# A change to a kernel

A Trainium2 kernel in Tile. Each change is traced through the code before it is run; then its result is given, and at the end why.

## The inputs

From the reference program:

~~~python
D_MODEL = 1024
BATCH = 1
SEQ = 256
DEPTH = 2
N_MIXERS = 4
ALPHA = (2 * DEPTH) ** 0.25
BETA = (8 * DEPTH) ** -0.25
LN_EPS = 1e-5
ML_HEADS = 4
ML_DV = D_MODEL // ML_HEADS
ML_DK = ML_DV // 2
ML_CHUNK = 64
ML_IN = 2 * ML_HEADS * ML_DK + 2 * D_MODEL + 4 * ML_HEADS
GLA_HEADS = 4
GLA_DK = D_MODEL // 2 // GLA_HEADS
GLA_DV = D_MODEL // GLA_HEADS
GLA_RANK = 16
GLA_TAU = 16.0
GLA_CHUNK = 32
GLA_IN = 2 * GLA_HEADS * GLA_DK + 2 * D_MODEL + 2 * GLA_RANK
LRU_WIDTH = D_MODEL
LRU_BLOCKS = 4
LRU_BW = LRU_WIDTH // LRU_BLOCKS
CONV_WIDTH = 4
LRU_C = 8.0
LRU_IN = 2 * LRU_WIDTH
MLA_HEADS = 8
MLA_NOPE = 128
MLA_ROPE = 64
MLA_DV = 128
MLA_Q_RANK = 384
MLA_KV_RANK = 256
MLA_IN = MLA_Q_RANK + MLA_KV_RANK + MLA_ROPE
ROPE_THETA = 10000.0
Q_BLOCK = 128
N_EXPERTS = 16
EXPERT_FF = 1024
CAPACITY_FACTOR = 2
N_MLSTM = (DEPTH - 0 + N_MIXERS - 1) // N_MIXERS
N_GLA = (DEPTH - 1 + N_MIXERS - 1) // N_MIXERS
N_LRU = (DEPTH - 2 + N_MIXERS - 1) // N_MIXERS
HEAD_DIM = 64
def setup_inputs(seed=0):
    out = dict(first_inputs(seed))
    for name, value in second_inputs(seed + 1).items():
        if name != "x":
            out[name + "_2"] = value
    for name, value in third_inputs(seed + 2).items():
        if name != "x":
            out[name + "_3"] = value
    return out
def setup_inputs(seed=0):
    import zlib
    import numpy as np
    out = dict(_drawn_inputs(seed))
    spreads = {}
    factors = {'mlstm_norm_g': 3.41,
     'gla_norm_g': 3.893,
     'l0_norm_g_2': 4.005,
     'l0_nsa_gate_b_2': 5.298,
     'l0_cmp_pe_k_2': 8.0,
     'mem_norm_g_2': 8.0,
     'pool_scale_3': 2.822,
     'c_w_in_3': 5.794,
     'c_w_out_3': 5.714,
     'rel_bias_3': 8.0,
     'final_norm_3': 2.789}
    for name, (base, spread) in spreads.items():
        noise = np.random.default_rng([zlib.crc32(name.encode()), seed]).standard_normal(out[name].shape)
        drawn = base * np.exp(spread * noise) if base else spread * noise
        out[name] = jnp.asarray(drawn.astype(out[name].dtype))
    for name, factor in factors.items():
        out[name] = (out[name] * factor).astype(out[name].dtype)
    return out
~~~

## The kernel

This version passes the check below. Parts that the changes do not touch are left out, as marked.

~~~python
import math
from contextlib import ExitStack
import numpy as np
import concourse.bass as bass
import concourse.tile as tile
from concourse import mybir
from concourse._compat import with_exitstack
import concourse._compat as _compat
def _quiet(msg, *args, **kwargs):
    kwargs.pop("level", None)
_compat.warn_once_per_call_stack = _quiet
_compat.log.warn_once_per_call_stack = _quiet
try:
    bass.log.warn_once_per_call_stack = _quiet
# ... lines 15 to 21 left out
OP = mybir.AluOpType
AX = mybir.AxisListType
PSUM = bass.MemoryType.PSUM
D = 1024
T = 256
P = 128
NT = 2
ALPHA = 4.0 ** 0.25
NEG = -1.0e30
def _consts():
# ... lines 32 to 47 left out
    c["c_slot"] = np.broadcast_to(np.arange(1, 33, dtype=np.float32)[None], (P, 32)).copy()
    wl = np.zeros((P, 2, 6, 2, 64), np.float32)
    pm = np.zeros((P, 7, P), np.float32)
    u, x = i[:, None], i[None, :]
    for l in range(7):
        w = 64 >> l
# ... lines 54 to 67 stand in the diff
    c["c_neg256"] = n256
    c["c_inv"] = np.broadcast_to((1.0 / 10000.0 ** (np.arange(0, 64, 2, dtype=np.float32) / 64)).astype(np.float32), (P, 32)).copy()
    c["c_rinv"] = (1.0 / 10000.0 ** np.linspace(0.0, 1.0, P, dtype=np.float32)).astype(np.float32)[:, None]
    t = np.arange(T).reshape(NT, P).T
    ok = (np.arange(16) * 16 + 31 <= t[:, :, None]) & (np.arange(16) < 15)
    c["c_cmp"] = np.stack([np.where(ok, 0.0, NEG), ok], 1).astype(np.float32)
    c["c_bd"] = (i[:, None] // 16 == np.arange(8)[None]).astype(np.float32)
    dec = np.zeros((P, 4, T), np.float64)
    s_, t_ = i[:, None], np.arange(T)[None]
# ... lines 77 to 80 left out
    band = np.zeros((2, P, 4, T), np.float64)
# ... lines 82 to 95 left out
class Net:
    def __init__(self, ctx, tc, a):
# ... lines 98 to 106 left out
        self.ps = pool("ps", 8, space=PSUM)
# ... lines 108 to 111 left out
        self.ident = self.const.tile([P, P], F32, name="ident")
        nc.scalar.dma_start(self.ident, a["c_ident"])
        self.tri = self.const.tile([P, 3, P], F32, name="tri")
# ... lines 115 to 120 left out
        nc.vector.tensor_scalar(self.al, self.ident, ALPHA, None, op0=OP.mult)
# ... lines 122 to 127 left out
        for w, kt, c0, n in jobs:
# ... lines 129 to 147 left out
            l = self.split_p.tile([P, 1024], F32R, tag="wl", name="wl")
# ... lines 149 to 161 left out
    def back(self, *gens):
        self.bg.extend(gens)
    def pump(self, n=1):
        for _ in range(n):
            while self.bg:
                try:
                    next(self.bg[0])
                    break
                except StopIteration:
                    self.bg.pop(0)
    def drain(self):
        while self.bg:
            self.pump()
    def bank(self, shape, dt=F32):
        return self.ps.tile(shape, dt, tag="ps", name="ps")
    def dense(self, xT, kt, n, evac):
        nc = self.nc
        xh, xl = xT
        ps = [self.bank([P, 512])[:, :n] for _ in range(NT)]
        k0 = 0
        while k0 < kt:
            m, wh, wl = self.piece(n)
            for k in range(m):
                kk = k0 + k
                for t in range(NT):
                    s = slice(t * P, (t + 1) * P)
                    nc.tensor.matmul(ps[t], xh[:, kk, s], wh[:, k], start=kk == 0, stop=False)
                    nc.tensor.matmul(ps[t], xh[:, kk, s], wl[:, k], start=False, stop=False)
                    nc.tensor.matmul(ps[t], xl[:, kk, s], wh[:, k], start=False, stop=kk == kt - 1)
            k0 += m
            if k0 == kt:
                for t in range(NT):
                    evac(t, ps[t])
            yield
# ... lines 196 to 199 left out
        ps = [self.bank([P, 2, T]) for _ in range(0, nt, 2)]
# ... lines 201 to 219 left out
        ps = self.bank([n, T])
# ... lines 221 to 234 left out
        ps = [[self.bank([P, 512]) for _ in range(2)] for _ in range(NT)]
# ... lines 236 to 253 left out
                            nc.tensor.matmul(o["ps"][t][c], y[:, j + k, s], wt[:, k, cs], start=f, stop=l)
# ... lines 255 to 263 left out
                    nc.vector.scalar_tensor_tensor(x[:, t, s], x[:, t, s], xs, o["ps"][t][c], op0=OP.mult, op1=OP.add)
                else:
                    nc.vector.scalar_tensor_tensor(x[:, t, s], o["ps"][t][c], ys, x[:, t, s], op0=OP.mult, op1=OP.add)
    def bcast(self, ap, n, tag="bc"):
        t = self.bc.tile([P, n], F32, tag=tag, name=tag)
        self.nc.gpsimd.dma_start(t, bass.AP(tensor=ap.tensor, offset=ap.offset, ap=[[0, P], [1, n]]))
        return t
    def rsqrt(self, v, shape, eps, scale=1.0, pool=None):
# ... lines 272 to 274 left out
        nc.vector.tensor_scalar(s, v, scale, eps, op0=OP.mult, op1=OP.add)
# ... lines 276 to 278 left out
        for _ in range(3):
# ... lines 280 to 284 left out
        return tuple(self.xtp.tile([P, 8, T], F32R, tag=t, name=t) for t in ("xTh", "xTl"))
    def yT_tiles(self, pool, kt, bufs=2):
        return tuple(pool.tile([P, kt, T], F32R, tag=t, name=t, bufs=bufs) for t in ("yTh", "yTl"))
    def to_T(self, src, w, dst, gain=None, bias=None, raw=None):
# ... lines 289 to 329 left out
    def normalize(self, src):
        nc, x = self.nc, self.x
        mu, r, nmr = self.moments(src)
        for c in range(2):
            s = slice(c * 512, (c + 1) * 512)
            last = nc.vector.tensor_scalar(x[:, 0, s], src(0, c), mu[:, :1], r[:, :1], op0=OP.subtract, op1=OP.mult)
# ... lines 336 to 346 left out
        nc.scalar.activation(e, e, AF.Exp, scale=-1.0)
        nc.scalar.activation(e, e, AF.Ln, bias=1.0)
# ... lines 349 to 352 left out
    def mlstm(self):
        nc, a, x = self.nc, self.a, self.x
        H, DK, DV = 4, 128, 256
        tri = self.tri
        with self.tc.tile_pool(name="ml", bufs=1) as po, self.tc.tile_pool(name="mlr", bufs=1, side="right") as pr:
# ... lines 358 to 361 left out
            nc.scalar.dma_start(gb, bass.AP(tensor=ap.tensor, offset=ap.offset, ap=[[0, P], [1, 16]]))
            ng = self.bcast(a["mlstm_norm_g"], D)
            xT = self.xT_tiles()
            self.to_T(x, D, xT)
            gt = po.tile([P, NT, 2, 2, H], F32, name="gt")
            gT = po.tile([16, T], F32, name="gT")
            qT = po.tile([P, H, T], F32, name="qT")
            kT = po.tile([P, H, T], F32, name="kT")
            sg = pr.tile([P, NT, D], F32, name="sg")
# ... lines 371 to 377 stand in the diff
                    nc.scalar.activation(sg[:, t, s], ps, AF.Sigmoid)
                    nc.gpsimd.tensor_tensor(sg[:, t, s], sg[:, t, s], ng[:, s], op=OP.mult)
                return ev
            self.back(self.dense_S(xT, 8, 16, lambda ps: nc.vector.tensor_copy(gT, ps)),
                      self.dense_T(xT, 8, 512, lambda j, ps: nc.vector.tensor_copy(kT[:, j:j + 2], ps)),
                      self.dense_T(xT, 8, 512, lambda j, ps: nc.scalar.activation(qT[:, j:j + 2], ps, AF.Copy, scale=DK ** -0.5)),
                      self.dense(xT, 8, 512, ev_v(0)), self.dense(xT, 8, 512, ev_v(1)),
                      self.dense(xT, 8, 512, ev_o(0)), self.dense(xT, 8, 512, ev_o(1)))
# ... lines 386 to 394 left out
            prep = self.prepare(pr)
# ... lines 396 to 425 left out
            pm = self.bank([P, NT, 2, H])
            for d in range(2):
                for t in range(NT):
                    nc.tensor.transpose(pm[:, t, d], M[d][:, t * P:(t + 1) * P], self.ident[:4, :4])
            lim = po.tile([P, NT, 2, H], F32, name="lim")
            nc.vector.tensor_tensor(lim, pm, B, op=OP.add)
            nc.scalar.activation(lim, lim, AF.Exp, scale=-1.0)
# ... lines 433 to 439 stand in the diff
                for t in range(NT):
                    o, r = (pe[0][:, :256], M[0]) if t == 0 else (pe[0][:, 256:], M[0][:, 128:])
# ... lines 442 to 447 left out
                nc.scalar.activation(E[h % 2][:, 0, :256], pe[0][:, :256], AF.Exp, bias=av[:, 0, 0, h:h + 1])
# ... lines 449 to 458 left out
                self.pump(2)
            for h in range(H):
# ... lines 461 to 486 stand in the diff
    def heads_out(self, hh, mv, sg, H, DV):
        nc = self.nc
        r = self.rsqrt(mv[:, :, :, 1], [P, NT, H], 1e-5)
        op = self.out_begin(8, residual=True)
        full = self.xT_tiles()
        for h in range(H + 1):
            if h < H:
                s = slice(h * DV, (h + 1) * DV)
                for t in range(NT):
# ... lines 496 to 501 stand in the diff
            if h:
                self.pump(2)
        self.drain()
# ... lines 505 to 515 left out
    def gla(self):
        nc, a, x = self.nc, self.a, self.x
        H, DK, DV = 4, 128, 256
        with self.tc.tile_pool(name="gl", bufs=1) as po, self.tc.tile_pool(name="glr", bufs=1, side="right") as pr:
            wl = po.tile([P, 2, 6, P], F32R, name="wl")
            nc.gpsimd.dma_start(wl, a["c_gla"])
            wt = po.tile([P, 6, P], F32R, name="wt")
# ... lines 523 to 525 left out
            sg = pr.tile([P, NT, D], F32, name="sg")
# ... lines 527 to 534 left out
            la = [po.tile([P, NT, 2, 512], F32R, name=f"la{i}") for i in range(2)]
            qk = [po.tile([P, 16, P], F32, name=f"qk{i}") for i in range(2)]
# ... lines 537 to 571 left out
            for t in range(NT):
                nc.vector.scalar_tensor_tensor(f[:, t], f[:, t], 0.0, e[:, t], op0=OP.min, op1=OP.subtract)
                nc.scalar.activation(la[0][:, t], f[:, t], AF.Copy)
                nc.vector.tensor_tensor(la[1][:, t], f[:, t], la[0][:, t], op=OP.subtract)
                self.pump(2)
            mv = pr.tile([P, NT, H, 2], F32, name="mv")
            def decays(h, t, qk):
                hs = slice(h * DK, (h + 1) * DK)
                kw = dict(skip_group_check=True)
# ... lines 581 to 606 stand in the diff
                mul(nc.gpsimd, qk[:, 1:12:2], k_, 6)
                mul(nc.vector, qk[:, 12:14], q_, 2)
                mul(nc.gpsimd, qk[:, 14:15], k_, 1)
            def scores(h, t, qk, S):
# ... lines 611 to 619 left out
            def values(h, S):
                pn = self.bank([P, NT, DV])
# ... lines 622 to 625 left out
                for t in range(NT):
                    hs = hx[:, t, h * DV:(h + 1) * DV]
# ... lines 628 to 630 left out
            for h in range(H):
# ... lines 632 to 640 left out
                pc = self.bank([P, 2, P])
                nc.tensor.matmul(pc[:, 0], qk0[:, 14], qk1[:, 13], start=True, stop=True)
# ... lines 643 to 651 stand in the diff
        E, CAP, EX = 16, 32, 7
        with self.tc.tile_pool(name="moex", bufs=1, reuse_waits="tile") as px, \
                self.tc.tile_pool(name="moey", bufs=1, reuse_waits="tile") as py_, \
                self.tc.tile_pool(name="moe", bufs=1, reuse_waits="tile") as po:
# ... lines 656 to 687 left out
            wr, cs, rb = self.router[i]
            xf = self.xT_tiles()[0].bitcast(F32)
            for j in range(0, 8, 2):
                pt = self.bank([P, 2, T])
# ... lines 692 to 708 left out
            mx = po.tile([P, NT], F32, name="mx")
# ... lines 710 to 861 left out
            self.drain()
# ... lines 863 to 896 left out
    def rstd(self, src, p):
        nc = self.nc
        s2 = self.sm.tile([P, NT, 2], F32, tag="s2", name="s2")
        self.sum_sq(src, s2)
        ss = self.sm.tile([P, NT], F32, tag="ss", name="ss")
        nc.vector.tensor_tensor(ss, s2[:, :, 0], s2[:, :, 1], op=OP.add)
        r = p.tile([P, NT], F32, tag="rstd", name="rstd")
        nc.vector.tensor_copy(r, self.rsqrt(ss, [P, NT], 1e-6, 1.0 / D))
        return r
    def prep(self):
        with self.tc.tile_pool(name="prep", bufs=1) as p:
# ... lines 908 to 912 left out
        at = 0
# ... lines 914 to 927 left out
        nc.sync.dma_start(pj, bass.AP(tensor=pos.tensor, offset=pos.offset, ap=[[0, P], [1, T]]))
# ... lines 929 to 934 left out
        pt = self.bank([P, 18, 8])
# ... lines 936 to 947 left out
        src = scr[:, :]
# ... lines 949 to 952 left out
        self.stack = self.const.tile([P, 16], F32, name="stack")
# ... lines 954 to 976 left out
        self.rope = self.sin_cos(p, ang, [P, NT, 32], "er")
# ... lines 978 to 1006 left out
        xT = self.xT_tiles()
        self.to_T(self.x, D, xT, gain=self.gains[:, i])
# ... lines 1009 to 1012 left out
        pr = self.bank([P, NT, P])
# ... lines 1014 to 1022 left out
    def weave(self, gen, n=1):
        for _ in gen:
            self.pump(n)
    def attend(self, p2, n, q_of, k_of, v_of, done, causal=True, mask=None, bias=None):
# ... lines 1027 to 1035 left out
        mx = [p2.tile([P, 8], F32, tag="at_mx", name="at_mx", bufs=4) for _ in range(NT)]
        kw = dict(skip_group_check=True)
# ... lines 1038 to 1070 left out
        def value(i):
            t, wd, hs = groups[i]
# ... lines 1073 to 1095 left out
    def even(self):
        nc, a = self.nc, self.a
        with self.tc.tile_pool(name="ev", bufs=1) as po, self.tc.tile_pool(name="ev2", bufs=2) as p2:
# ... lines 1099 to 1107 left out
            for j, nm in enumerate("kkv"):
# ... lines 1109 to 1113 left out
            xT = self.xT_tiles()
            sz = po.tile([P, NT, 1280], F32, name="sz")
# ... lines 1116 to 1126 stand in the diff
                tm = p2.tile([P, 512], F32, tag="rot", name="rot")[:, :nh * 64].rearrange("p (h a d) -> p h a d", a=2, d=32)
                cb = cos[:, t][:, None, None, :].to_broadcast([P, nh, 2, 32])
                sb = sin[:, t][:, None, :].to_broadcast([P, nh, 32])
# ... lines 1130 to 1132 left out
                nc.gpsimd.tensor_tensor(o[:, :, 0], o[:, :, 0], tm[:, :, 0], op=OP.subtract)
                nc.gpsimd.tensor_tensor(o[:, :, 1], o[:, :, 1], tm[:, :, 1], op=OP.add)
            def turned(o, src, scale=1.0):
                nt = o.shape[1]
                for j in range(0, nt, 2):
                    pt = self.bank([P, 2, T])
# ... lines 1139 to 1142 left out
            def rotated():
                tmp = p2.tile([P, NT, 512], F32, tag="rq", name="rq")
                return tmp, self.dense(xT, 8, 512, lambda t, ps: rot(tmp[:, t], ps, t, 8))
            def turn_later(o, tmp, scale=1.0):
                return self.later(lambda: turned(o, lambda t, j: tmp[:, t, j * P:(j + 1) * P], scale))
# ... lines 1148 to 1150 left out
            nvw = po.tile([P, NT, P], F32, name="nvw")
            gates = po.tile([P, NT, 24], F32, name="gates")
# ... lines 1153 to 1160 stand in the diff
                for i in range(2):
                    nc.scalar.activation(kcvc[:, t, 1, :, i], ps[:, 128:256].rearrange("p (g d) -> p g d", g=2), AF.Copy, scale=rt)
                dup(kdup[:, t, 0], t, ps[:, 256:384])
                nc.scalar.activation(nvs[:, t], ps[:, 384:512], AF.Copy, scale=rt)
            def ev2(t, ps):
                dup(kdup[:, t, 1], t, ps[:, :128])
                nc.scalar.activation(nvw[:, t], ps[:, 128:256], AF.Copy, scale=r[:, t:t + 1])
                nc.vector.scalar_tensor_tensor(gates[:, t], ps[:, 256:280], r[:, t:t + 1], gb, op0=OP.mult, op1=OP.add)
            ksT, kwT = (po.tile([P, 2, T], F32, tag=n, name=n) for n in ("ksT", "kwT"))
            nqT, mqT = (po.tile([P, 4, T], F32, name=n) for n in ("nqT", "mqT"))
            def ev_z(y0, n):
                return lambda t, ps: nc.scalar.activation(sz[:, t, y0:y0 + n], ps, AF.Copy, scale=r[:, t:t + 1])
            def ev_e(t, ps):
# ... lines 1174 to 1180 stand in the diff
                pt = self.bank([P, 2, T])
                for g in range(2):
                    for t in range(NT):
                        nc.tensor.transpose(pt[:, g, t * P:(t + 1) * P], kcvc[:, t, j, g].rearrange("p a d -> p (a d)"), self.ident)
                for i in range(2):
                    s = slice(64 * i, 64 * i + 64)
                    for g in range(2):
                        src = pt[s, g]
                        nc.vector.tensor_copy(bl[s, j, :, g, :15], bass.AP(tensor=src.tensor, offset=src.offset + i,
                                                                            ap=[src.ap[0], [2, 16], [16, 15]]))
            pp = self.bank([P, 2, 16])
            for j in range(2):
# ... lines 1193 to 1199 stand in the diff
                for l in range(16):
                    nc.tensor.matmul(ph, w1[:, j, l], bl[:, j, l], start=l == 0, stop=l == 15)
                hb = p2.tile([64, 2, 16], F32, tag="hb", name="hb")
                nc.vector.tensor_copy(hb, ph)
                hd = po.tile([64, 2, 16], F32, name=f"hid{j}")
                nc.vector.memset(hd, 0.0)
# ... lines 1206 to 1224 stand in the diff
            kcT = po.tile([P, 2, 16], F32, name="kcT")
            pk = self.bank([P, 2, 16])
# ... lines 1227 to 1238 left out
            def compressed():
# ... lines 1240 to 1244 left out
                sc = po.tile([P, NT, 8, 16], F32, name="sc")
# ... lines 1246 to 1248 left out
                mx = po.tile([P, NT, 8], F32, name="cmx")
# ... lines 1250 to 1258 left out
                pt = self.bank([P, NT, P])
# ... lines 1260 to 1264 left out
                for t in range(NT):
                    pc = self.bank([P, 8, 64])
# ... lines 1267 to 1289 left out
            self.drain()
# ... lines 1291 to 1295 left out
            for k in range(0, 10, 2):
                yT = tuple(q[:, k % 8:k % 8 + 2] for q in full)
                self.to_T(y[:, :, k * P:(k + 2) * P], 2 * P, yT)
                self.drain()
                self.back(self.out_feed(op, yT, 2))
            self.drain()
# ... lines 1302 to 1309 left out
    def odd(self):
        nc, a = self.nc, self.a
        H, DV = 4, 512
        with self.tc.tile_pool(name="od", bufs=1) as po, self.tc.tile_pool(name="od2", bufs=2) as p2:
# ... lines 1314 to 1400 left out
            self.drain()
# ... lines 1402 to 1408 left out
            for h in range(H):
                values(h)
                self.drain()
# ... lines 1412 to 1427 left out
            yT = turn(3)
            self.back(self.out_feed(op, yT, 4))
            self.drain()
# ... lines 1431 to 1444 left out
        xT = self.xT_tiles()
        self.to_T(x, D, xT, gain=self.gains[:, 18])
# ... lines 1447 to 1458 left out
    def ffn(self, which, layer):
        nc = self.nc
        with self.tc.tile_pool(name="ff", bufs=1) as po, self.tc.tile_pool(name="ff2", bufs=2) as p2:
# ... lines 1462 to 1470 left out
            def turn(g, m):
                hT = tuple(q[:, :m // P] for q in self.yT_tiles(p2, 4))
                self.to_T(g, m, hT)
# ... lines 1474 to 1479 stand in the diff
                if prev:
                    self.pump(2)
# ... lines 1482 to 1487 stand in the diff
                    self.back(self.out_feed(op, hT, prev[1] // P))
                    if i == last:
                        self.pump(2)
                        hT = turn(g, m)
                        self.back(self.out_feed(op, hT, m // P))
                    self.drain()
                prev = (g, m)
            self.out_end(op, 1.0, 0.5)
# ... lines 1496 to 1521 stand in the diff
                def ev(j, ps):
                    Rb = R[:, None, :].to_broadcast([P, 2, T])
                    s = sg[:, c + j:c + j + 2]
# ... lines 1525 to 1528 left out
            def ev_val(c):
                return lambda j, ps: nc.vector.tensor_tensor(z[:, c + j:c + j + 2, 32:], ps, sg[:, c + j:c + j + 2], op=OP.mult)
            self.back(self.dense_T(xT, 8, 256, ev_gate(0)), self.dense_T(xT, 8, 256, ev_val(0)),
                      self.dense_T(xT, 8, 256, ev_gate(2)), self.dense_T(xT, 8, 256, ev_val(2)),
# ... lines 1533 to 1584 stand in the diff
            for c in range(4):
                nc.tensor.matmul(pm, ones, o[:, c], start=c == 0, stop=c == 3)
            self.pump(1)
# ... lines 1588 to 1594 stand in the diff
                nc.tensor.matmul(pv, ones, sq[:, c], start=c == 0, stop=c == 3)
            self.drain()
            rr = self.rsqrt(pv, [P, T], 1e-6, 1.0 / 512, po)
            for c in range(4):
                nc.vector.tensor_tensor(o[:, c], o[:, c], rr, op=OP.mult)
                nc.scalar.activation(o[:, c], o[:, c], AF.Silu, scale=cw[:, c, 32:33], bias=cw[:, c, 33:34])
                nc.scalar.activation(yT[0][:, 4 + c], o[:, c], AF.Copy)
                nc.vector.tensor_tensor(yT[1][:, 4 + c], o[:, c], yT[0][:, 4 + c], op=OP.subtract)
# ... lines 1603 to 1608 stand in the diff
                  (wo[:512], 4, 0, D), (wo[512:], 4, 0, D))
    def dsa(self):
        nc, a = self.nc, self.a
        with self.tc.tile_pool(name="ds", bufs=1) as po, self.tc.tile_pool(name="ds2", bufs=2) as p2:
# ... lines 1613 to 1615 left out
            bias = po.tile([P, 16, T], F32, name="bias")
            dst = self.t5[:, :]
# ... lines 1618 to 1652 left out
            def indexer():
                sc = []
# ... lines 1655 to 1701 left out
            self.drain()
# ... lines 1703 to 1710 left out
            self.drain()
# ... lines 1712 to 1714 left out
            self.drain()
# ... lines 1716 to 1766 left out
~~~

## The check

Each version is built for the chip and then run in the instruction-level simulator with its race detector on. The run must end, and the outputs must be finite and agree with the reference within bounds. A version can fail by a data race, a semaphore race, a deadlock, NaN or inf, wrong values, a read of memory that it has not written, or a refusal by the build. The simulator fills memory that was never written with NaN and refuses most reads of bytes that still belong to an earlier tile. Tile gives a tile its slot at its first write; tiles of one tag take their slots in the order in which the code first writes them, while other ready work may be reordered; a deadlock over slots is found when the kernel is built.

## Change 1, to the kernel above

~~~diff
--- before.py
+++ after.py
@@ -54,14 +54,14 @@
         odd = (i // w) % 2 == 1
         m = (x // (2 * w)) * 2 * w + w
         if l < 6:
-            wl[:, 0, l, 0] = ((u >= m) & (u <= x))[:, odd]
-            wl[:, 0, l, 1] = ((u > x) & (u < m))[:, ~odd]
+            wl[:, 0, l, 1] = ((u >= m) & (u <= x))[:, odd]
+            wl[:, 0, l, 0] = ((u > x) & (u < m))[:, ~odd]
             wl[:, 1, l, 0] = ((u >= x) & (u < m))[:, ~odd]
             wl[:, 1, l, 1] = ((u >= m) & (u < x))[:, odd]
         pm[:, l] = (u // (2 * w) == x // (2 * w)) & (u // w != x // w)
     c["c_gla"] = wl.reshape(P, 2, 6, P)
     last = [(u == x) & (x % 2 == 1), (u == x) & (x % 2 == 0)]
-    c["c_glatop"] = np.stack([u >= x, u > x, u <= x, u < x] + last, 1).astype(np.float32)
+    c["c_glatop"] = np.stack([last[0], u > x, u <= x, last[1], u >= x, u < x], 1).astype(np.float32)
     c["c_pair"] = pm
     n256 = np.zeros((P, T), np.float32)
     n256[:, P:] = neg.T
@@ -371,7 +371,7 @@
             hh = pr.tile([P, NT, D], F32, name="hh")
             mv = pr.tile([P, NT, H, 2], F32, name="mv")
             def ev_v(c):
-                return lambda t, ps: nc.scalar.activation(v[:, t, c * 512:(c + 1) * 512], ps, AF.Copy)
+                return lambda t, ps: nc.scalar.activation(v[:, t, 2 * c:2 * c + 2, :DV], ps.rearrange("p (h d) -> p h d", h=2), AF.Copy)
             def ev_o(c):
                 s = slice(c * 512, (c + 1) * 512)
                 def ev(t, ps):
@@ -433,7 +433,8 @@
             self.pump(1)
             E = [po.tile([P, 2, 384], F32, name=f"E{i}") for i in range(2)]
             W = [po.tile([P, 2, 384], F32, name=f"W{h}") for h in range(H)]
-            v = po.tile([P, NT, D], F32, name="v")
+            v = po.tile([P, NT, H, DV + 1], F32, name="v")
+            nc.gpsimd.memset(v[:, :, :, DV:], 1.0)
             for h in range(H):
                 next(prep, None)
                 pe = [self.bank([P, 384]) for _ in range(2)]
@@ -461,26 +462,21 @@
                 w0, w1 = W[h][:, 0], W[h][:, 1]
                 parts = {(0, 0): [(0, w0[:, :128])], (0, 1): [(0, w0[:, 128:256]), (1, w0[:, 256:])],
                          (1, 0): [(0, w1[:, :128]), (1, w1[:, 128:256])], (1, 1): [(1, w1[:, 256:])]}
-                pd = self.bank([P, NT, 2])
-                pn = [self.bank([P, 2, DV]) for _ in range(NT)]
-                for t in range(NT):
+                rd = pr.tile([P, NT, 2], F32, tag="rd", name="rd", bufs=2)
+                for t in range(NT):
+                    pn = [self.bank([P, DV + 1]) for _ in range(2)]
                     for d in range(2):
                         pp = parts[d, t]
                         for i, (s, wt) in enumerate(pp):
-                            nc.tensor.matmul(pn[t][:, d], wt, v[:, s, h * DV:(h + 1) * DV], start=i == 0, stop=i == len(pp) - 1)
-                        for i, (s, wt) in enumerate(pp):
-                            nc.tensor.matmul(pd[:, t, d:d + 1], wt, tri[:, 2, :1], start=i == 0, stop=i == len(pp) - 1)
-                rd = pr.tile([P, NT, 2], F32, tag="rd", name="rd", bufs=2)
-                nc.scalar.activation(rd, pd, AF.Abs)
-                nc.vector.tensor_tensor(rd, rd, lim[:, :, :, h], op=OP.max)
-                nc.vector.reciprocal(rd, rd)
-                for t in range(NT):
+                            nc.tensor.matmul(pn[d], wt, v[:, s, h], start=i == 0, stop=i == len(pp) - 1)
+                        nc.scalar.activation(rd[:, t, d:d + 1], pn[d][:, DV:], AF.Abs)
+                    nc.vector.tensor_tensor(rd[:, t], rd[:, t], lim[:, t, :, h], op=OP.max)
+                    nc.vector.reciprocal(rd[:, t], rd[:, t])
                     hs = hh[:, t, h * DV:(h + 1) * DV]
-                    nc.scalar.activation(hs, pn[t][:, 0], AF.Copy, scale=rd[:, t, :1])
-                    nc.vector.scalar_tensor_tensor(hs, pn[t][:, 1], rd[:, t, 1:], hs, op0=OP.mult, op1=OP.add)
+                    nc.scalar.activation(hs, pn[0][:, :DV], AF.Copy, scale=rd[:, t, :1])
+                    nc.vector.scalar_tensor_tensor(hs, pn[1][:, :DV], rd[:, t, 1:], hs, op0=OP.mult, op1=OP.add)
                     self.stats(hs, 1, mv[:, t, h])
                 self.pump(2)
-            self.drain()
             self.heads_out(hh, mv, sg, H, DV)
     def ln_gb(self, i, j):
         return self.bcast(self.a["ln_g"][i, j], D), self.bcast(self.a["ln_b"][i, j], D)
@@ -496,6 +492,8 @@
                     nc.vector.tensor_scalar(hh[:, t, s], hh[:, t, s], mv[:, t, h, :1], r[:, t, h:h + 1],
                                             op0=OP.subtract, op1=OP.mult)
                     nc.vector.tensor_tensor(hh[:, t, s], hh[:, t, s], sg[:, t, s], op=OP.mult)
+                if h == 0:
+                    self.drain()
                 yT = tuple(q[:, 2 * h:2 * h + 2] for q in full)
                 self.to_T(hh[:, :, s], DV, yT)
                 self.back(self.out_feed(op, yT, 2))
@@ -581,26 +579,25 @@
                 for b in range(4):
                     px = self.bank([P, 4, P])
                     flat = px.rearrange("p a b -> p (a b)")
+                    at = lambda off, *ap: bass.AP(tensor=flat.tensor, offset=flat.offset + off, ap=[flat.ap[0], *ap])
                     first = True
+                    for d in range(2):
+                        if b < 3:
+                            o = at(64, [256, 2], [64, 2], [1, 64]) if d == 0 else at(0, [256, 2], [192, 2], [1, 64])
+                            w_ = wl[:, d, 2 * b:2 * b + 2]
+                        else:
+                            j = 2 - d if t == 0 else 1 + d
+                            o, w_ = at(0, [j * P, 2], [1, P]), wt[:, 3 * d:3 * d + 2 + t:1 + t]
+                        for s in la:
+                            nc.tensor.matmul(o, s[:, t, d, hs], w_, start=first, stop=s is la[1], **kw)
+                            first = False
                     if b < 3:
                         for l in (2 * b, 2 * b + 1):
                             w = 64 >> l
-                            for d in range(2):
-                                off = (l % 2) * 256 + (w if d == 0 else 0)
-                                step = 128 - w if d == 0 else 128 + w
-                                o = bass.AP(tensor=flat.tensor, offset=flat.offset + off,
-                                            ap=[flat.ap[0], [step, 2], [2 * w, 64 // w], [1, w]])
-                                for s in la:
-                                    nc.tensor.matmul(o, s[:, t, d, hs], wl[:, d, l], start=first, stop=s is la[1], **kw)
-                                    first = False
+                            nc.scalar.activation(qk[:, 2 * l:2 * l + 2].rearrange("p j (n a w) -> p (j n) a w", a=2, w=w),
+                                                 at((l % 2) * 256, [w, P // w], [P, 2], [1, w]), AF.Exp, scale=1.0 / 16)
                     else:
-                        dq, dk, iq, ik = ((1, 0, 0, 1), (0, 1, 2, 3))[t]
-                        for j, d, i in ((0, 0, 4), (0, 1, 5), (1, dq, iq), (2, dk, ik)):
-                            for s in la:
-                                nc.tensor.matmul(px[:, j], s[:, t, d, hs], wt[:, i], start=first, stop=s is la[1], **kw)
-                                first = False
-                    n = 4 if b < 3 else 3
-                    nc.scalar.activation(qk[:, 4 * b:4 * b + n], px[:, :n], AF.Exp, scale=1.0 / 16)
+                        nc.scalar.activation(qk[:, 12:15], px[:, :3], AF.Exp, scale=1.0 / 16)
                 q_, k_ = qT[:, h, t * P:(t + 1) * P], kT[:, h, t * P:(t + 1) * P]
                 mul = lambda eng, o, y, n: eng.tensor_tensor(o, o, y[:, None, :].to_broadcast([P, n, P]), op=OP.mult)
                 mul(nc.vector, qk[:, 0:12:2], q_, 6)
@@ -643,9 +640,9 @@
                 nc.tensor.matmul(pc[:, 1], qk1[:, 14], qk0[:, 13], start=True, stop=True)
                 nc.scalar.activation(Sh[:, 0, P:], pc[:, 0], AF.Copy)
                 nc.scalar.activation(Sh[:, 1, :P], pc[:, 1], AF.Copy)
-                self.pump(1)
+                if h < H - 1:
+                    self.pump(1)
             values(H - 1, S[1])
-            self.drain()
             self.heads_out(hx, mv, sg, H, DV)
     def moe(self, i, mem=False):
         nc, a, x = self.nc, self.a, self.x
@@ -1116,11 +1113,7 @@
             self.to_T(self.x, D, xT, gain=self.gains[:, 19], bias=self.gains[:, 20],
                       raw=sz.rearrange("p t n -> p (t n)")[:, :8 * T].rearrange("p (k t) -> p k t", k=8))
             self.affine(1, 1, [(nc.vector, 0, slice(0, 512)), (nc.gpsimd, 1, slice(0, D)), (nc.vector, 0, slice(512, D))])
-            r = self.rstd(self.x, po)
             cos, sin = (po.tile([P, NT, 32], F32, name=n) for n in ("cosr", "sinr"))
-            for t in range(NT):
-                for o, s in ((cos, self.rope[0]), (sin, self.rope[1])):
-                    nc.vector.tensor_scalar(o[:, t], s[:, t], r[:, t:t + 1], None, op0=OP.mult)
             def rot(dst, ps, t, nh):
                 v = ps.rearrange("p (h a d) -> p h a d", a=2, d=32)
                 o = dst.rearrange("p (h a d) -> p h a d", a=2, d=32)
@@ -1153,8 +1146,9 @@
             def dup(dst, t, ps):
                 tmp = p2.tile([P, P], F32, tag="kd", name="kd")
                 rot(tmp, ps, t, 2)
-                for i in range(2):
-                    nc.gpsimd.tensor_copy(dst[:, :, i], tmp.rearrange("p (g d) -> p g d", g=2))
+                src = tmp.rearrange("p (g d) -> p g d", g=2)
+                nc.scalar.activation(dst[:, :, 0], src, AF.Copy)
+                nc.gpsimd.tensor_copy(dst[:, :, 1], src)
             def ev1(t, ps):
                 rt = r[:, t:t + 1]
                 dup(kcvc[:, t, 0], t, ps[:, :128])
@@ -1174,7 +1168,13 @@
                 nc.vector.tensor_scalar(eq[:, t], ps[:, :256], r[:, t:t + 1], None, op0=OP.mult)
                 ev_z(1024, 256)(t, ps[:, 256:])
             nq_, g_nq = rotated()
-            self.back(self.dense(xT, 8, 512, ev1), g_nq, self.dense(xT, 8, 280, ev2))
+            mq_, g_mq = rotated()
+            self.back(self.dense(xT, 8, 512, ev1), g_nq, self.dense(xT, 8, 280, ev2), g_mq)
+            self.pump(2)
+            r = self.rstd(self.x, po)
+            for t in range(NT):
+                for o, s in ((cos, self.rope[0]), (sin, self.rope[1])):
+                    nc.vector.tensor_scalar(o[:, t], s[:, t], r[:, t:t + 1], None, op0=OP.mult)
             self.pump(6)
             bl = po.tile([P, 2, 16, 2, 16], F32, tag="mv", name="bl")
             for j in range(2):
@@ -1193,7 +1193,7 @@
                 nc.tensor.transpose(pp[:, j], pe[:, j], self.ident[:16, :16])
             nc.vector.tensor_copy(bl[:, :, :, :, 15], pp[:, :, :, None].to_broadcast([P, 2, 16, 2]))
             turned(ksT, lambda t, j: kdup[:, t, 0, j].rearrange("p a d -> p (a d)"))
-            self.pump(3)
+            self.pump(2)
             hid = []
             for j in range(2):
                 ph = self.bank([64, 2, 16])
@@ -1206,19 +1206,18 @@
                 for g in range(2):
                     nc.scalar.activation(hd[:, g, :15], hb[:, g, :15], AF.Silu, bias=hb[:, g, 15:])
                 hid.append(hd)
-                self.pump(2)
+                self.pump(1)
             turned(nqT, lambda t, j: nq_[:, t, j * P:(j + 1) * P], 0.125)
             nc.scalar.activation(gates, gates, AF.Exp, scale=-1.0)
             nc.vector.tensor_scalar(gates, gates, 1.0, None, op0=OP.add)
             nc.vector.reciprocal(gates, gates)
-            mq_, g_mq = rotated()
+            self.pump(3)
             mk_, g_mk = rotated()
-            self.drain()
             mv = po.tile([P, NT, 512], F32, tag="mv", name="mv")
             eq = po.tile([P, NT, 512], F32, tag="eq", name="eq")[:, :, :256]
             turned(kwT, lambda t, j: kdup[:, t, 1, j].rearrange("p a d -> p (a d)"))
             mkT = po.tile([P, 4, T], F32, tag="mkT", name="mkT")
-            self.back(g_mq, g_mk, turn_later(mqT, mq_, 0.125),
+            self.back(g_mk, turn_later(mqT, mq_, 0.125),
                       self.dense(xT, 8, 512, lambda t, ps: nc.scalar.activation(mv[:, t], ps, AF.Copy, scale=r[:, t:t + 1])),
                       turn_later(mkT, mk_), self.dense(xT, 8, 512, ev_e),
                       self.dense(xT, 8, 512, ev_z(0, 512)), self.dense(xT, 8, 512, ev_z(512, 512)))
@@ -1474,6 +1473,7 @@
                 return hT
             op = prev = None
             last = len(self.FF) - 1
+            prep = self.mix_prep() if (which, layer) == (1, 0) else iter(())
             for i, (c, m) in enumerate(self.FF):
                 g = p2.tile([P, NT, 512], F32, tag="g", name="g")
                 self.back(self.dense(xT, 8, m, ev_g(g, m)))
@@ -1482,6 +1482,7 @@
                     hT = turn(*prev)
                 self.back(self.dense(xT, 8, m, ev_u(g, m)))
                 self.drain()
+                next(prep, None)
                 if prev:
                     if op is None:
                         op = self.out_begin(2816 // P)
@@ -1496,26 +1497,39 @@
     def mix_plan(self):
         w, wo = self.a["ab_w_in_3"][0], self.a["ab_w_out_3"][0]
         self.plan(*((w, 8, c, 256) for c in (1024, 512, 1280, 768)), (w, 8, 0, 512), (wo[:512], 4, 0, D), (wo[512:], 4, 0, D))
+    TAPS_PE = (1, 6, 11, 16, 21, 26)
+    TAPS_POOL = (3, 8, 10, 13, 15, 18, 20, 23, 28)
+    def mix_prep(self):
+        nc, a = self.nc, self.a
+        self.mix_pool = self.tc.tile_pool(name="mxr", bufs=1, side="right")
+        po = self.mix_pool.__enter__()
+        cw_r = po.tile([35, 512], F32, name="cw_r")
+        nc.gpsimd.dma_start(cw_r[:31], a["conv_w_3"][0])
+        for j, n in enumerate(("conv_b_3", "conv_ln_g_3", "conv_ln_b_3", "pool_scale_3")):
+            nc.gpsimd.dma_start(cw_r[31 + j:32 + j], a[n])
+        band = po.tile([P, NT, 4, T], F32, name="band")
+        nc.gpsimd.dma_start(band, a["c_band"])
+        pw = po.tile([P, 4, P], F32, name="pw")
+        nc.gpsimd.dma_start(pw, a["pool_w_3"][0].rearrange("g c d -> c g d"))
+        z = po.tile([P, 4, 32 + T], F32, name="z")
+        nc.gpsimd.memset(z[:, :, :32], 0.0)
+        cw = po.tile([P, 4, 36], F32, name="cw")
+        taps = po.tile([P, 4, len(self.TAPS_PE), P], F32, name="taps")
+        yield
+        pc = self.bank([P, 4, 40])
+        for c in range(4):
+            nc.tensor.transpose(pc[:, c, :35], cw_r[:, c * P:(c + 1) * P], self.ident[:35, :35])
+        nc.vector.tensor_copy(cw[:, :, :35], pc[:, :, :35])
+        for c in range(4):
+            for i, k in enumerate(self.TAPS_PE):
+                nc.gpsimd.tensor_scalar(taps[:, c, i], self.ident, cw[:, c, k:k + 1], None, op0=OP.mult)
+        self.mix_tiles = band, pw, z, cw, taps
     def mix(self):
         nc, a = self.nc, self.a
-        TAPS_POOL = tuple(range(3, 31, 3))
-        with self.tc.tile_pool(name="mx", bufs=1) as po, self.tc.tile_pool(name="mx2", bufs=2) as p2:
-            cw_r = po.tile([35, 512], F32, name="cw_r")
-            nc.gpsimd.dma_start(cw_r[:31], a["conv_w_3"][0])
-            for j, n in enumerate(("conv_b_3", "conv_ln_g_3", "conv_ln_b_3", "pool_scale_3")):
-                nc.gpsimd.dma_start(cw_r[31 + j:32 + j], a[n])
-            band = po.tile([P, NT, 4, T], F32, name="band")
-            nc.gpsimd.dma_start(band, a["c_band"])
-            pw = po.tile([P, 4, P], F32, name="pw")
-            nc.gpsimd.dma_start(pw, a["pool_w_3"][0].rearrange("g c d -> c g d"))
+        band, pw, z, cw, taps = self.mix_tiles
+        TAPS_PE, TAPS_POOL = self.TAPS_PE, self.TAPS_POOL
+        with self.tc.tile_pool(name="mx", bufs=1) as po, self.tc.tile_pool(name="mx2", bufs=3) as p2:
             xT, r = self.pre(4, po)
-            pc = self.bank([P, 4, 40])
-            for c in range(4):
-                nc.tensor.transpose(pc[:, c, :35], cw_r[:, c * P:(c + 1) * P], self.ident[:35, :35])
-            cw = po.tile([P, 4, 36], F32, name="cw")
-            nc.vector.tensor_copy(cw[:, :, :35], pc[:, :, :35])
-            z = po.tile([P, 4, 32 + T], F32, name="z")
-            nc.gpsimd.memset(z[:, :, :32], 0.0)
             sg = po.tile([P, 4, T], F32, name="sg")
             up = po.tile([P, NT, 512], F32, name="up")
             def ev_gate(c):
@@ -1533,52 +1547,68 @@
                       self.dense(xT, 8, 512, lambda t, ps: nc.scalar.activation(up[:, t], ps, AF.Copy, scale=r[:, t:t + 1])))
             o = po.tile([P, 4, T], F32, name="o")
             o2 = po.tile([P, 4, T], F32, name="o2")
-            dve = [k for k in range(1, 31) if k not in TAPS_POOL]
+            dve = [k for k in range(1, 31) if k not in TAPS_POOL + TAPS_PE]
             def conv(c0):
                 cs = slice(c0, c0 + 2)
+                n = len(TAPS_POOL)
                 def product(dst, k):
                     for c in (c0, c0 + 1):
                         nc.scalar.activation(dst[:, c - c0], z[:, c, 2 + k:2 + k + T], AF.Copy, scale=cw[:, c, k:k + 1])
-                for c in (c0, c0 + 1):
-                    nc.scalar.activation(o[:, c], z[:, c, 2:2 + T], AF.Identity, scale=cw[:, c, 0:1], bias=cw[:, c, 31:32])
-                product(o2[:, cs], TAPS_POOL[0])
-                n = len(TAPS_POOL) - 1
-                for i, k in enumerate(TAPS_POOL[1:]):
-                    tp = p2.tile([P, 2, T], F32, tag="tap", name="tap")
-                    product(tp, k)
-                    nc.gpsimd.tensor_tensor(o2[:, cs], o2[:, cs], tp, op=OP.add)
+                pt = self.bank([P, 2, T])
+                for i, k in enumerate(TAPS_POOL):
+                    if i == 0:
+                        product(o[:, cs], 0)
+                        product(o2[:, cs], k)
+                    else:
+                        tp = p2.tile([P, 2, T], F32, tag="tap", name="tap")
+                        product(tp, k)
+                        nc.gpsimd.tensor_tensor(o2[:, cs], o2[:, cs], tp, op=OP.add)
                     for kk in dve[i * len(dve) // n:(i + 1) * len(dve) // n]:
                         for c in (c0, c0 + 1):
                             nc.vector.scalar_tensor_tensor(o[:, c], z[:, c, 2 + kk:2 + kk + T], cw[:, c, kk:kk + 1], o[:, c],
                                                            op0=OP.mult, op1=OP.add)
+                    if i == (5 if c0 else 1):
+                        for c in (c0, c0 + 1):
+                            for j, kk in enumerate(TAPS_PE):
+                                nc.tensor.matmul(pt[:, c - c0], taps[:, c, j], z[:, c, 2 + kk:2 + kk + T], start=j == 0,
+                                                 stop=kk == TAPS_PE[-1])
+                    if i == n - 1:
+                        tp = p2.tile([P, 2, T], F32, tag="tap", name="tap")
+                        for c in (c0, c0 + 1):
+                            nc.scalar.activation(tp[:, c - c0], pt[:, c - c0], AF.Identity, bias=cw[:, c, 31:32])
+                        nc.gpsimd.tensor_tensor(o2[:, cs], o2[:, cs], tp, op=OP.add)
                     yield
+            def pool_branch():
+                for g in range(0, 4, 2):
+                    pp = self.bank([P, 2, T])
+                    for i in range(2):
+                        for s in range(NT):
+                            nc.tensor.matmul(pp[:, i], up[:, s, (g + i) * P:(g + i + 1) * P], band[:, s, g + i], start=s == 0, stop=s == 1)
+                    nc.scalar.activation(ypT[:, g:g + 2], pp, AF.Copy)
+                    yield
+                for g in range(0, 4, 2):
+                    pp = self.bank([P, 2, T])
+                    for i in range(2):
+                        nc.tensor.matmul(pp[:, i], pw[:, g + i], ypT[:, g + i], start=True, stop=True)
+                        sc = cw[:, g + i, 34:35]
+                        nc.scalar.activation(yT[0][:, g + i], pp[:, i], AF.Copy, scale=sc)
+                        nc.vector.scalar_tensor_tensor(yT[1][:, g + i], pp[:, i], sc, yT[0][:, g + i], op0=OP.mult, op1=OP.subtract)
+                    yield
+            def weave(gen, k):
+                for i, _ in enumerate(gen):
+                    if i % 2 == 1 and i // 2 < k:
+                        self.pump(1)
             self.pump(1)
             R = self.spread(r, po)
             self.pump(3)
-            self.weave(conv(0))
             yT = self.yT_tiles(po, 8, 1)
-            cv = conv(2)
-            next(cv)
-            self.drain()
             ypT = po.tile([P, 4, T], F32, name="ypT")
-            for g in range(0, 4, 2):
-                pp = self.bank([P, 2, T])
-                for i in range(2):
-                    for s in range(NT):
-                        nc.tensor.matmul(pp[:, i], up[:, s, (g + i) * P:(g + i + 1) * P], band[:, s, g + i], start=s == 0, stop=s == 1)
-                nc.scalar.activation(ypT[:, g:g + 2], pp, AF.Copy)
-            for g in range(0, 4, 2):
-                pp = self.bank([P, 2, T])
-                for i in range(2):
-                    nc.tensor.matmul(pp[:, i], pw[:, g + i], ypT[:, g + i], start=True, stop=True)
-                    sc = cw[:, g + i, 34:35]
-                    nc.scalar.activation(yT[0][:, g + i], pp[:, i], AF.Copy, scale=sc)
-                    nc.vector.scalar_tensor_tensor(yT[1][:, g + i], pp[:, i], sc, yT[0][:, g + i], op0=OP.mult, op1=OP.subtract)
+            self.back(pool_branch())
+            weave(conv(0), 4)
+            weave(conv(2), 4)
+            self.pump(2)
             op = self.out_begin(8)
             self.back(self.out_feed(op, yT, 4))
-            for i, _ in enumerate(cv):
-                if i % 3 == 0:
-                    self.pump(1)
             nc.vector.tensor_tensor(o, o, o2, op=OP.add)
             ones = self.tri[:, 2]
             pm = self.bank([P, T])
@@ -1588,7 +1618,7 @@
             mu = po.tile([P, T], F32, name="mu")
             nc.scalar.activation(mu, pm, AF.Copy, scale=1.0 / 512)
             nc.vector.tensor_tensor(o, o, mu[:, None, :].to_broadcast([P, 4, T]), op=OP.subtract)
-            sq = po.tile([P, 4, T], F32, tag="sq", name="sq")
+            sq = sg
             nc.scalar.activation(sq, o, AF.Square)
             pv = self.bank([P, T])
             for c in range(4):
@@ -1603,6 +1633,7 @@
             self.back(self.out_feed(op, tuple(q[:, 4:] for q in yT), 4))
             self.drain()
             self.out_end(op, 1.0, 1.0)
+        self.mix_pool.__exit__(None, None, None)
     def dsa_plan(self):
         w, wo = self.a["c_w_in_3"][0], self.a["c_w_out_3"][0]
         self.plan((w, 8, 3584, 72), *((w, 8, c, 512) for c in (3072, 0, 1024, 2048, 512, 1536, 2560)),
~~~

### Trace

1. Diff in order.
 - `_consts`: `c_gla` direction 0 swaps its halves; `c_glatop` planes are permuted.
 - `mlstm`: `v` becomes [P,2,4,257] with a ones column; `pd` goes; `pn` is one bank per direction; `rd` is filled in columns; the drain goes.
 - `heads_out`: drain at h == 0, after the `sg` multiply.
 - `gla`: `decays` has new PSUM layouts and Exp reads; the last pump and the drain go.
 - `even`: `r`, `cos`, `sin` move later, `dup` is split over two engines, `g_mq` is queued earlier, pump counts change.
 - `ffn`/`mix`: `mix_prep` opens right-side pool `mxr`; six taps move to TensorE; a pool branch becomes a generator; `sq = sg`.

2. GLA levels. Direction 0 now holds ~odd (k) in columns 0-63 and odd (q) in 64-127; direction 1 holds ~odd (q), then odd (k). `at(64, [256, 2], [64, 2], [1, 64])` puts k-even at 64..127 and q-odd at 128..191 of each level. `at(0, [256, 2], [192, 2], [1, 64])` puts q-even at 0..63 and k-odd at 192..255. All 512 columns are written once. The Exp reads `[w, P // w], [P, 2], [1, w]`: outer index j*64/w+n gives j*64+n*w, and a adds 128. So j=0, a=0 is q-even, j=0, a=1 q-odd, j=1 k-even and k-odd. The output view `(j n) a w` merges j (stride 128) with n (stride 2w, count 64/w), which is uniform. At l=0, w=64, n=1; at l=3, w=8, n=8; at l=5, w=2, n=32. Plane 2l gets q and 2l+1 gets k, as the multiplies `0:12:2` and `1:12:2` expect.

3. GLA bank flags. Does the single start lose data? The first matmul clears the bank's bits and overwrites; `la[1]` adds on its columns; direction 1 meets clear bits, overwrites, then adds. The Trainium skill's PSUM page states this for a matmul without `first_mm`.

4. GLA b=3. New `wt` order: last0, u>x, u<=x, last1, u>=x, u<x.
 - t=0, d=0: j=2, slice 0:2, last0 to plane 0 and u>x to plane 2.
 - t=0, d=1: j=1, slice 3:5, last1 to plane 0 and u>=x to plane 1.
 - t=1, d=0: j=1, slice 0:3:2, last0 and u<=x to planes 0 and 1.
 - t=1, d=1: j=2, slice 3:6:2, last1 and u<x to planes 0 and 2.
 These equal the old (plane, d, mask) triples. Plane 0 should sum both directions, and does: its bits are set by d=0, so d=1 adds. `px[:, :3]` is fully written.

5. mLSTM values. `nc.gpsimd.memset(v[:, :, :, DV:], 1.0)` fills column 256 before any matmul; `ev_v` fills 2c:2c+2, :256 from 512 columns. Each `pn[d]` has 257 fp32 = 1028 bytes, within one 2 KiB bank. Column 256 sums the weights, which `pd` formed with a column of `tri[:, 2]`, the same plane that `mix` names `ones`. Does (0,1), with two matmuls, survive? Each direction has its own bank, so start clears nobody else. All four `rd` columns are written before use; `lim[:, t, :, h]` is [P,2]. Two banks per t, released after the ACT and DVE reads, leave room in eight.

6. Removed mLSTM drain: is `sg` read before `ev_o` is emitted? A `wl` slot of 1024 columns gives two k-tiles per 512-column piece, so four yields each; the queue is about 1+6*4=25. `kT` and `qT` need nine yields before the head loop, so with the pump after `lim` nine are spent there. The head loop's 8 make 17, just what both `ev_v` need, and the value loop's 8 make 25. `ev_o(0)`, which h=0 reads, was out at 21; evac precedes the last yield. The visible counts close it.

7. `heads_out` and `full`. Could `full` take the slot of the old xT while leftover pieces still read it? Its first visible write is `to_T`, after the h == 0 drain, and a slot comes at first write. For `gla` only the last pump is withheld; the queue lines are left out, so its exact count is not visible. A remainder of a few pieces would belong to the last item, and later heads' columns are drained in time if it is the second `sg` half. `out_begin` is hidden; at most four banks plus two open dense banks fit.

8. `even` order. `r` is used by `ev1`, evacuated at the fourth yield; `pump(2)` stops earlier if the queue begins with it, so `r`, `cos` and `sin` exist first. `affine` still precedes `rstd`. Queue: 4+4+3+4=15 (280 columns take three k-tiles per piece). 2+6=8 finishes ev1 and nq, so `kcvc`, `kdup[:, t, 0]` and `nq_` are ready. 2+1+1 makes 12, past ev2 at 11 (or 12 if it had four), so `gates` is written before Exp. `pump(3)` reaches 15, finishing mq; so the removed drain had nothing left. Weight order ev1, nq, ev2, mq, mk is unchanged. `rq` has two slots: nq, mq, then mk after `turned(nqT...)` has read nq. `mv` shares a tag with `bl`, whose last reads were emitted in the hid loop. `dup` writes disjoint halves from SBUF.

9. `mix_prep`. First `next` opens the pool and loads; the second transposes, copies `cw` and builds `taps`. FF pieces of at most 512 over 2816 give at least six trips, so both run. GpSimd reads `ident` and `cw`, both SBUF; only VectorE reads `pc`. `mxr` holds 2048+8192+2048+4608+576+12288 = 29,760 bytes on the right side while the left ff pools are open; the total cannot be formed. It is closed after the inner pools. The call order that puts ffn (1, 0) ahead of `mix` is left out.

10. `mix` pumps. 256-column dense_T gives two yields: `ev_gate` needs `R`, made after `pump(1)`. pump 1+3=4: z[0:2] ready for conv(0). `weave` pumps at i=1,3,5,7: 8, z[2:4] ready before conv(2). Next four: `up` done at 12. `pump(2)` then runs both `ypT` halves. The queue keeps the two `yT` halves ahead of `out_feed`.

11. Conv. 9 Pool + 6 PE + 15 DVE + tap 0 = 31. Slices i*15//9 go 0..1, then e.g. 6..8 at i=4, and 13..15 at i=8. `pt` matmuls come at i=1 or 5, the read at i=8. The second column group's start clears bits but not the finished first half's data. Reads end at 2+30+256=288, the width of z. Bias column 31 is added once, in the last `tp`. `sq = sg` overwrites after the last `ev_val` read, an ordering Tile tracks.

12. Forecast. No printed line yields a fault. The riskiest new access is the re-laid `px` read, closed by the matching AP arithmetic of step 2; next is `sg` before the moved drain, closed by 25 pumps for 25 yields. Residual doubt lies in SBUF room for `mxr` and the hidden gla queue. The version is expected to pass.

Verdict before the run: it passes the check (chance of passing: 83 in 100).

### Result

The version passed the check.

## Why change 1 passed

A near version read memory that it had not written, or went out of bounds:

~~~text
RuntimeError: Attempt to read data for sbuf tensor gates_6513 (id: 875) accessed memory that's potentially conflicting with
  - x4_6198 (line 675, id: 815)
~~~

From that version to this one (the hunks that bear on the fault; 9 others are left out):

~~~diff
--- before.py
+++ after.py
@@ -1178,5 +1176,5 @@
                 for o, s in ((cos, self.rope[0]), (sin, self.rope[1])):
                     nc.vector.tensor_scalar(o[:, t], s[:, t], r[:, t:t + 1], None, op0=OP.mult)
-            self.pump(5)
+            self.pump(6)
             bl = po.tile([P, 2, 16, 2, 16], F32, tag="mv", name="bl")
             for j in range(2):
@@ -1195,7 +1193,6 @@
                 nc.tensor.transpose(pp[:, j], pe[:, j], self.ident[:16, :16])
             nc.vector.tensor_copy(bl[:, :, :, :, 15], pp[:, :, :, None].to_broadcast([P, 2, 16, 2]))
-            self.pump(1)
             turned(ksT, lambda t, j: kdup[:, t, 0, j].rearrange("p a d -> p (a d)"))
-            self.pump(1)
+            self.pump(2)
             hid = []
             for j in range(2):
~~~

A tight place is `gates`. It is first written by `ev2`, in the last piece of `self.dense(xT, 8, 280, ev2)`, and read by `nc.scalar.activation(gates, gates, AF.Exp, scale=-1.0)`. Whether the write is emitted first depends only on a count of pumps.

In the passing version the advances before that read are `pump(2)`, `pump(6)`, `pump(2)` and one per trip of the two-trip hid loop: 12. By the 1024-column `wl` slot (`piece` itself is left out), the advances up to that evacuation are four for `ev1`, four for `g_nq` and those of `ev2`, so 12 covers a third item of up to four pieces.

The near version has `pump(5)`, `pump(1)` and `pump(1)` in place of 6 and 2, with no other count changed in the hunks shown: 11. Its message says a read of `gates` touched memory of the earlier tile `x4`. The message names the tile, not the reading instruction; the Exp is the first reader in the printed lines. So the `ev2` item likely takes four pieces, and its evacuation falls on advance 12.

The change of `pump(5)` to `pump(6)` supplies the missing advance; in the other hunk 1 + 1 becomes 2, with no net gain. Deciding rule: for most reads, a tile must be written, in emission order, before it is read. It comes from the check as stated and the message.

On a chip. No chip run of this version is shown, and a pass in the simulator leaves that open.

The trace in hindsight. The forecast was right. Step 8 decided it: it counted 12 advances and kept the case "or 12 if it had four", which closes `gates`, though with no spare advance.

Step 8 is very probably false in "4+4+3+4=15" and "280 columns take three k-tiles per piece": with three pieces the near version's 11 advances would have sufficed, so the item likely takes four and the queue 16.

By the same count, also false there: "reaches 15, finishing mq" and "so the removed drain had nothing left". After 15 advances one piece of `g_mq` remains. It runs first in the later queue, before `turn_later(mqT, mq_, 0.125)`, so the pass survives.

Steps 6, 7, 9 and 10 rested partly on left-out lines: earlier mLSTM pumps, gla's queue, pool space and `dense_T`. The pass settles these doubts for the simulator.

To carry over. When a drain is replaced by counted pumps, count the advances up to each read of a tile that a queued generator writes in its last piece, and test the count against the larger possible number of pieces.
